# Rescheduling of the adaptive-norm preparation inside the projection waves, and of the RG-LRU block steps inside the merge

A Trainium2 kernel in raw Bass, reviewed for correctness before it was run.

## The reference

~~~python
import math
import jax, jax.numpy as jnp
from jax import lax
import numpy as np
D_MODEL = 4096
BATCH = 1
SEQ = 256
DEPTH = 1
CHUNK = 64
Q_BLOCK = 128
HEAD_DIM = 128
ATTN_WIDTH = D_MODEL // 2
ATTN_HEADS = ATTN_WIDTH // HEAD_DIM
RNN_WIDTH = D_MODEL // 2
RNN_BLOCKS = 16
RNN_BLOCK_DIM = RNN_WIDTH // RNN_BLOCKS
CONV_W = 4
RG_C = 8.0
N_BRANCH = 2
EPS = 1e-6
IN_SPLITS = (ATTN_WIDTH, ATTN_WIDTH, ATTN_WIDTH, ATTN_WIDTH, ATTN_HEADS, RNN_WIDTH, RNN_WIDTH)
IN_COLS = sum(IN_SPLITS)
kernel_name = "hybrid_fox_rglru_gated_merge"
def _rms(xf, eps=EPS):
    return xf * lax.rsqrt(jnp.mean(jnp.square(xf), axis=-1, keepdims=True) + eps)
def _split_cols(p):
    idx = np.cumsum(IN_SPLITS)[:-1].tolist()
    return jnp.split(p, idx, axis=-1)
def _forgetting_attention(q, k, v, log_f):
    B, H, S, Dh = q.shape
    n_blocks = S // Q_BLOCK
    scale = 1.0 / math.sqrt(Dh)
    F = jnp.cumsum(log_f, axis=-1)
    k_pos = jnp.arange(S)
    def block(i):
        start = i * Q_BLOCK
        q_blk = lax.dynamic_slice_in_dim(q, start, Q_BLOCK, axis=2)
        F_q = lax.dynamic_slice_in_dim(F, start, Q_BLOCK, axis=2)
        s = jnp.einsum('bhqd,bhkd->bhqk', q_blk, k) * scale
        s = s + (F_q[..., :, None] - F[..., None, :])
        q_pos = start + jnp.arange(Q_BLOCK)
        mask = q_pos[:, None] >= k_pos[None, :]
        s = jnp.where(mask, s, jnp.float32(-1e30))
        p = jax.nn.softmax(s, axis=-1)
        return jnp.einsum('bhqk,bhkd->bhqd', p, v)
    out = lax.map(block, jnp.arange(n_blocks))
    out = jnp.transpose(out, (1, 2, 0, 3, 4)).reshape(B, H, S, Dh)
    return out
def _causal_depthwise_conv(x, w, b):
    S = x.shape[1]
    xp = jnp.pad(x, ((0, 0), (CONV_W - 1, 0), (0, 0)))
    out = b
    for tap in range(CONV_W):
        out = out + xp[:, tap:tap + S, :] * w[tap]
    return out
def _rg_lru(xr, w_rg_a, b_rg_a, w_rg_x, b_rg_x, lru_lambda):
    B, S, W = xr.shape
    xb = xr.reshape(B, S, RNN_BLOCKS, RNN_BLOCK_DIM)
    r = jax.nn.sigmoid(jnp.einsum('bsnd,nde->bsne', xb, w_rg_a).reshape(B, S, W) + b_rg_a)
    i = jax.nn.sigmoid(jnp.einsum('bsnd,nde->bsne', xb, w_rg_x).reshape(B, S, W) + b_rg_x)
    log_a = -RG_C * r * jax.nn.softplus(-lru_lambda)
    a = jnp.exp(log_a)
    mult = jnp.sqrt(-jnp.expm1(2.0 * log_a))
    bx = mult * (i * xr)
    def combine(left, right):
        a_l, b_l = left
        a_r, b_r = right
        return a_l * a_r, a_r * b_l + b_r
    _, h = lax.associative_scan(combine, (a, bx), axis=1)
    return h
def setup_inputs(seed: int = 0) -> dict:
    key = jax.random.key(seed)
    ks = jax.random.split(key, 24)
    D = D_MODEL
    f32 = jnp.float32
    nrm = lambda k, shape, s: jax.random.normal(k, shape, f32) * s
    x = nrm(ks[0], (BATCH, SEQ, D), 1.0)
    c = nrm(ks[1], (BATCH, D), 1.0)
    w_ada = nrm(ks[2], (D, 3 * D), 0.5 * D ** -0.5)
    b_ada = nrm(ks[3], (3 * D,), 0.02)
    norm_w = 1.0 + nrm(ks[4], (D,), 0.02)
    w_in = nrm(ks[5], (D, IN_COLS), D ** -0.5)
    b_f = 3.0 + nrm(ks[6], (ATTN_HEADS,), 0.5)
    q_norm_w = 1.0 + nrm(ks[7], (HEAD_DIM,), 0.02)
    k_norm_w = 1.0 + nrm(ks[8], (HEAD_DIM,), 0.02)
    conv_w = nrm(ks[9], (CONV_W, RNN_WIDTH), CONV_W ** -0.5)
    conv_b = nrm(ks[10], (RNN_WIDTH,), 0.02)
    w_rg_a = nrm(ks[11], (RNN_BLOCKS, RNN_BLOCK_DIM, RNN_BLOCK_DIM), RNN_BLOCK_DIM ** -0.5)
    b_rg_a = nrm(ks[12], (RNN_WIDTH,), 0.02)
    w_rg_x = nrm(ks[13], (RNN_BLOCKS, RNN_BLOCK_DIM, RNN_BLOCK_DIM), RNN_BLOCK_DIM ** -0.5)
    b_rg_x = nrm(ks[14], (RNN_WIDTH,), 0.02)
    a_base = jax.random.uniform(ks[15], (RNN_WIDTH,), f32, 0.9, 0.999)
    sig_l = a_base ** (1.0 / RG_C)
    lru_lambda = jnp.log(sig_l) - jnp.log1p(-sig_l)
    w_br_attn = nrm(ks[16], (ATTN_WIDTH, D), ATTN_WIDTH ** -0.5)
    w_br_rnn = nrm(ks[17], (RNN_WIDTH, D), RNN_WIDTH ** -0.5)
    w_gate = nrm(ks[18], (D, N_BRANCH * D), D ** -0.5)
    b_gate = nrm(ks[19], (N_BRANCH * D,), 0.02)
    w_out = nrm(ks[20], (D, D), D ** -0.5)
    return {"x": x, "c": c, "w_ada": w_ada, "b_ada": b_ada, "norm_w": norm_w,
            "w_in": w_in, "b_f": b_f, "q_norm_w": q_norm_w, "k_norm_w": k_norm_w,
            "conv_w": conv_w, "conv_b": conv_b, "w_rg_a": w_rg_a, "b_rg_a": b_rg_a,
            "w_rg_x": w_rg_x, "b_rg_x": b_rg_x, "lru_lambda": lru_lambda,
            "w_br_attn": w_br_attn, "w_br_rnn": w_br_rnn, "w_gate": w_gate,
            "b_gate": b_gate, "w_out": w_out}
def reference(x, c, w_ada, b_ada, norm_w, w_in, b_f, q_norm_w, k_norm_w, conv_w, conv_b,
              w_rg_a, b_rg_a, w_rg_x, b_rg_x, lru_lambda, w_br_attn, w_br_rnn, w_gate,
              b_gate, w_out):
    dt = x.dtype
    f32 = jnp.float32
    B, S, D = x.shape
    mod = jnp.dot(jax.nn.silu(c.astype(f32)), w_ada.astype(f32)) + b_ada.astype(f32)
    shift, scale, gate_res = jnp.split(mod, 3, axis=-1)
    for _layer in range(DEPTH):
        h = _rms(x.astype(f32)) * norm_w.astype(f32)
        h = (h * (1.0 + scale[:, None, :]) + shift[:, None, :]).astype(dt)
        proj = jnp.einsum('bsd,de->bse', h, w_in)
        q, k, v, z_a, f_logit, x_r, z_r = _split_cols(proj)
        def heads(t):
            return t.reshape(B, S, ATTN_HEADS, HEAD_DIM).transpose(0, 2, 1, 3).astype(f32)
        qh = _rms(heads(q)) * q_norm_w.astype(f32)
        kh = _rms(heads(k)) * k_norm_w.astype(f32)
        vh = heads(v)
        log_f = jax.nn.log_sigmoid(f_logit.astype(f32) + b_f.astype(f32))
        log_f = jnp.transpose(log_f, (0, 2, 1))
        att = _forgetting_attention(qh, kh, vh, log_f)
        att = att.transpose(0, 2, 1, 3).reshape(B, S, ATTN_WIDTH)
        y_a = (att * jax.nn.silu(z_a.astype(f32))).astype(dt)
        y_a = jnp.einsum('bsw,wd->bsd', y_a, w_br_attn)
        xc = _causal_depthwise_conv(x_r.astype(f32), conv_w.astype(f32), conv_b.astype(f32))
        hr = _rg_lru(xc, w_rg_a.astype(f32), b_rg_a.astype(f32), w_rg_x.astype(f32),
                     b_rg_x.astype(f32), lru_lambda.astype(f32))
        y_r = (hr * jax.nn.silu(z_r.astype(f32))).astype(dt)
        y_r = jnp.einsum('bsw,wd->bsd', y_r, w_br_rnn)
        g = jax.nn.sigmoid(jnp.einsum('bsd,de->bse', h, w_gate).astype(f32) + b_gate.astype(f32))
        g_a, g_r = jnp.split(g, N_BRANCH, axis=-1)
        merged = (g_a * y_a.astype(f32) + g_r * y_r.astype(f32)).astype(dt)
        out = jnp.einsum('bsd,de->bse', merged, w_out)
        x = (x.astype(f32) + gate_res[:, None, :] * out.astype(f32)).astype(dt)
    return x
_drawn_inputs = setup_inputs
def setup_inputs(seed=0):
    import zlib
    import numpy as np
    out = dict(_drawn_inputs(seed))
    spreads = {}
    factors = {'b_ada': 3.884,
     'norm_w': 8.0,
     'b_f': 6.715,
     'q_norm_w': 8.0,
     'k_norm_w': 8.0,
     'conv_b': 6.569,
     'w_rg_a': 2.871,
     'b_rg_a': 64.0,
     'b_rg_x': 41.322,
     'b_gate': 21.846}
    for name, (base, spread) in spreads.items():
        noise = np.random.default_rng([zlib.crc32(name.encode()), seed]).standard_normal(out[name].shape)
        drawn = base * np.exp(spread * noise) if base else spread * noise
        out[name] = __import__('jax').numpy.asarray(drawn.astype(out[name].dtype))
    for name, factor in factors.items():
        out[name] = (out[name] * factor).astype(out[name].dtype)
    return out
~~~

## The kernel before

This version passed the check below.

Parts that the change does not touch are left out, as marked.

~~~python
from contextlib import ExitStack
import concourse.bass as bass
from concourse import mybir
F32 = mybir.dt.float32
F32R = mybir.dt.float32r
ALU = mybir.AluOpType
ACT = mybir.ActivationFunctionType
AX = mybir.AxisListType
ds = bass.ds
P = 128
D = 4096
SEQ = 256
NT = SEQ // P
KT = D // P
HEADS = 16
WIDTH = HEADS * P
BLOCKS = WIDTH // P
TAPS = 4
EPS = 1e-6
CW = 512
UK = 2
UROWS = UK * P
BPJ = CW // P
LAND = 4
PARTS = 2
ACCS = 2
WAVES = 4
HALVES = 2
JPB = 10
WU = D // WAVES // UROWS
GU = D // UROWS
RU = WIDTH // UROWS
CH = D // CW
XR_COL = 4 * WIDTH + HEADS
ZR_COL = XR_COL + WIDTH
BODY = JPB * WU
# ... lines 37 to 44 left out
K_BLK, V_BLK, ZA_BLK, XR_BLK, ZR_BLK = 16, 32, 48, 64, 80
ADA_T = D // P
LOG1P_TERMS = 7
FREE = 1
class Steps:
    def __init__(self, eng, sem):
        self.eng, self.sem, self.base, self.n = eng, sem, 0, 0
        self.last = None
    def did(self, instruction, sem=None, value=None):
        if sem is None:
            self.n += 1
# ... lines 56 to 70 left out
def build(nc, x, c, w_ada, b_ada, norm_w, w_in, b_f, q_norm_w, k_norm_w, conv_w, conv_b,
# ... lines 72 to 74 left out
    with ctx:
# ... lines 76 to 84 left out
        def psum(name, shape):
            return ctx.enter_context(nc.psum_tensor(name, shape, F32))
        def sem(name):
            return ctx.enter_context(nc.semaphore(name))
        KB = 1024
# ... lines 90 to 127 left out
        K = KB
# ... lines 129 to 181 left out
        xs_rdy, xs_t, colsum, mod_rdy = sem("xs_rdy"), sem("xs_t"), sem("colsum"), sem("mod_rdy")
        h_mod, h_rnd, h_rdy = sem("h_mod"), sem("h_rnd"), sem("h_rdy")
        wf_hi, wf_rdy, f_done = sem("wf_hi"), sem("wf_rdy"), sem("f_done")
        lf_in, lf_e = sem("lf_in"), sem("lf_e")
# ... lines 186 to 194 left out
        wrg_in, xz_rdy, xz_t, tap0, xc_rdy, rg_done = (sem("wrg_in"), sem("xz_rdy"), sem("xz_t"),
                                                       sem("tap0"), sem("xc_rdy"), sem("rg_done"))
        ri_rdy, m2_rdy, mult_rdy, hh_rdy, yr_h, yr_rdy = (sem("ri_rdy"), sem("m2_rdy"),
                                                          sem("mult_rdy"), sem("hh_rdy"),
                                                          sem("yr_h"), sem("yr_rdy"))
        racc_rdy, rsum, rg_rdy, rbias_in = sem("racc_rdy"), sem("rsum"), sem("rg_rdy"), sem("rbias_in")
        res_landed = [sem(f"res_landed{i}") for i in range(LAND)]
        mt_t, mt_h, mt_rdy = sem("mt_t"), sem("mt_h"), sem("mt_rdy")
        xo_in = [sem(f"xo_in{i}") for i in range(2)]
        out_rdy = sem("out_rdy")
        stored = [sem(f"stored{i}") for i in range(2)]
        rows = lambda w: w.rearrange("(k p) n -> p k n", p=P)
        w_in_v, w_gate_v, w_out_v = rows(w_in), rows(w_gate), rows(w_out)
        w_ba_v, w_br_v = rows(w_br_attn), rows(w_br_rnn)
        ada_v = w_ada.rearrange("(p t) (s n) -> p t s n", t=ADA_T, s=3)
        x_v = x.rearrange("b (t p) n -> p (b t) n", p=P)
        y_v = y.rearrange("b (t p) n -> p (b t) n", p=P)
        block = ctx.enter_context(nc.Block())
        heads_at = heads_plan()
        BLK_AT = lambda i: 1 + 12 * i
        wf_thrice = wf[:].unsqueeze(2).to_broadcast([P, KT, 3, HEADS])
        def landed_at(n0, u):
            return (n0 + (u - u % LAND)) * (16 // LAND) + 16
        def mt_ps(k):
            return ps_t[:].rearrange("p a b c d -> p (a b) c d")
        @block.gpsimd
        def _(pool):
            pool.memset(ident[:], 0.0).then_inc(consts, 1)
            pool.memset(mask[:], 0.0).then_inc(consts, 1)
            pool.memset(ones[:], 1.0).then_inc(consts, 1)
            pool.wait_ge(consts, 3)
            pool.affine_select(out=ident[:], in_=ident[:], compare_op=ALU.not_equal, fill=1.0,
                               base=0, pattern=[[-1, P]], channel_multiplier=1).then_inc(consts, 1)
            pool.affine_select(out=mask[:], in_=mask[:], compare_op=ALU.is_ge, fill=-1e30,
                               base=0, pattern=[[-1, P]], channel_multiplier=1).then_inc(consts, 1)
        @block.sync
        def _(sp_):
            def load(n0, u, src):
                sp_.wait_ge(split_done, n0 + u + 1)
                sp_.dma_start(land[:, u % LAND], src).then_inc(landed[u % LAND], 16)
            def load_ada(hg, t):
                sp_.wait_ge(ada_used, 32 * hg + t + 1)
                sp_.dma_start(ada_land[:, t % LAND],
                              ada_v[:, t, 0:2, ds(hg * CW, CW)]).then_inc(ada_landed[t % LAND], 16)
            def load_xs(hg):
                if not isinstance(hg, int) or hg > 0:
                    sp_.wait_ge(xs_t, hg)
                sp_.dma_start(xs[:], x_v[:, :, ds(hg * CW, CW)]).then_inc(xs_in, 16)
            one = lambda v: v.rearrange("(a b) -> a b", b=P)
            sp_.dma_start(cvec[:], c.rearrange("b (p t) -> (b p) t", t=ADA_T)).then_inc(c_in, 16)
            for t in range(LAND):
                load_ada(0, t)
            sp_.dma_start(raw1[0:64, :], one(b_ada)[0:64, :]).then_inc(small_in, 16)
            sp_.dma_start(raw1[64:96, :], one(norm_w)).then_inc(small_in, 16)
# ... lines 249 to 254 left out
            sp_.dma_start(raw2[112:128, :], one(lru_lambda)).then_inc(small_in, 16)
            sp_.wait_ge(cleared, 1)
            sp_.dma_start(bf_col[0:16, :], b_f.rearrange("(a b) -> a b", b=1)).then_inc(small_in, 16)
            sp_.dma_start(bf_col[32:48, :], b_f.rearrange("(a b) -> a b", b=1)).then_inc(small_in, 16)
            for t in range(NT):
                sp_.dma_start(x_full[:, t, :], x_v[:, t, :]).then_inc(x_in, 16)
            for hg in range(2):
                load_xs(hg)
                for t in range(ADA_T):
                    if hg > 0 or t >= LAND:
                        load_ada(hg, t)
            def wave_body(g, b, ada):
                n0 = (g * 2 + b) * BODY
                hg = g * 2 + b + 2
                for i in range(JPB):
                    col = (b * 8 + i) * CW if i < 8 else (b * 2 + i - 8) * CW + XR_COL
                    for u in range(WU):
                        load(n0, i * WU + u, w_in_v[:, ds(g * WU * UK + u * UK, UK), ds(col, CW)])
                        if ada and i < 8:
                            load_ada(hg, i * WU + u)
                    if ada and i == 0:
                        load_xs(hg)
            with sp_.Fori(0, WAVES - 1) as g:
                with sp_.Fori(0, HALVES) as b:
                    wave_body(g, b, True)
            sp_.wait_ge(ada_used, 256 + LAND)
            sp_.dma_start(wf[:], w_in_v[:, :, 4 * WIDTH:XR_COL]).then_inc(wf_in, 16)
            with sp_.Fori(0, HALVES) as b:
                wave_body(WAVES - 1, b, False)
            with sp_.Fori(0, 2) as it:
                for i in range(2):
                    for u in range(GU):
                        load(N_HEADS0 + it * 2 * GU, i * GU + u,
                             w_in_v[:, u * UK:(u + 1) * UK, ds((it * 2 + i) * CW + ZR_COL, CW)])
            b_gate_v = b_gate.rearrange("(a n) -> a n", a=1)
            b_ada_v = b_ada.rearrange("(a n) -> a n", a=1)
            def merge(cc, r):
                n0 = (N_MR0 if r else N_MA0) + cc * (GU + RU)
                col = sp_.snap(cc * CW)
                for u in range(GU + RU):
                    if u < GU:
                        load(n0, u, w_gate_v[:, u * UK:(u + 1) * UK, ds(col + r * D, CW)])
                    else:
                        src = w_br_v if r else w_ba_v
                        v = u - GU
                        load(n0, u, src[:, v * UK:(v + 1) * UK,
                                        ds((cc + 1) * CW - CW if r and v == 0 else col, CW)])
                    if u == 6:
                        sp_.wait_ge(ya_rdy, HEADS)
                        sp_.wait_ge(gate_used, (CH + 2 * cc if r else cc) + FREE)
                        for t in range(NT):
                            sp_.dma_start(gate[:, t], b_gate_v[:, ds(cc * CW + r * D, CW)]
                                          .to_broadcast([P, CW])).then_inc(bias_in, 16)
                    if not r and u in (3, 15):
                        i = u // 12
                        sp_.wait_ge(ya_rdy, HEADS)
                        n = cc * 2 + i
                        sp_.wait_ge(rg_done, n + FREE)
                        sp_.dma_start(wrg[:, 0], w_rg_a[n]).then_inc(wrg_in, 16)
                        sp_.dma_start(wrg[:, 1], w_rg_x[n]).then_inc(wrg_in, 16)
# ... lines 315 to 320 left out
                    if r and u == 8:
                        sp_.wait_ge(yr_rdy, BLOCKS)
                        sp_.wait_ge(rg_rdy, cc + FREE)
                        sp_.dma_start(rbias[:], b_ada_v[:, ds(2 * D + cc * CW, CW)].to_broadcast([P, CW])
                                      ).then_inc(rbias_in, 16)
# ... lines 326 to 355 left out
        def _(act):
            st = Steps(act, act_step)
            def hi(n0, u):
                act.wait_ge(landed[u % LAND], landed_at(n0, u))
                act.wait_ge(hi_used, n0 + u + 1)
                if not (isinstance(n0, int) and n0 + u < 2):
                    act.wait_ge(split_done, n0 + u + LAND - PARTS + 1)
                act.activation(w_hi[:, u % PARTS], land[:, u % LAND], ACT.Copy).then_inc(hi_rdy, 1)
            def prep_scale(hg):
                act.wait_ge(xs_in, hg * 16 + 16)
                for t in range(NT):
                    act.activation(xs[:, t], xs[:, t], ACT.Copy, scale=rstd[:, t:t + 1]).then_inc(xs_rdy, 1)
            def prep_mod(hg, kks):
                if kks[0] == 0:
                    act.wait_ge(xs_t, hg + 1)
                    act.wait_ge(mod_rdy, hg + 1)
                    act.wait_ge(h_rdy, hg)
                for kk in kks:
                    act.activation(hmod[:, kk], ps_t[:, kk // 2, kk % 2], ACT.Identity,
# ... lines 375 to 384 left out
                act.activation(x_full[:, t], x_full[:, t], ACT.Square, accum_out=mx[:, t:t + 1]
                               ).then_inc(ss_rdy, 1)
            act.wait_ge(ms_rdy, 1)
            act.activation(mx[:], mx[:], ACT.Sqrt).then_inc(rt_rdy, 1)
            act.wait_ge(rstd_rdy, 1)
            for hg in range(2):
                prep_scale(hg)
                prep_mod(hg, range(4))
                prep_round(hg)
            def wave_body(g, b, ada):
                n0 = (g * 2 + b) * BODY
                hg = g * 2 + b + 2
                for i in range(JPB):
                    for u in range(WU):
                        hi(n0, i * WU + u)
                        if ada:
                            if (i, u) == (4, 0):
                                prep_scale(hg)
                            if (i, u) == (8, 3):
                                prep_mod(hg, (0, 1))
                            if (i, u) == (9, 0):
                                prep_mod(hg, (2, 3))
                            if (i, u) == (9, 1):
                                prep_round(hg)
                        elif isinstance(b, int):
                            if b == 0 and (i, u) == (0, 1):
                                act.wait_ge(wf_in, 16)
                                act.activation(wf_parts[:, :, 0], wf_thrice, ACT.Copy).then_inc(wf_hi, 1)
                            if b == 0 and (i, u) == (8, 2):
                                act.wait_ge(lf_in, 1)
                                act.activation(lt[:, 1], lt[:, 0], ACT.Exp, scale=-1.0).then_inc(lf_e, 1)
                            if b == 0 and 1 <= i < 9 and u == 3:
                                act.wait_ge(acc_free, n0 // BODY * JPB + i + ACCS)
                                for k in range(BPJ):
                                    for t in range(NT):
                                        if i > 1 or k or t:
                                            act.wait_ge(stat, ((i - 1) * BPJ + k) * NT + t)
                                        blk_no = (i - 1) * BPJ + k
                                        act.activation(junk[:], store[:, blk_no, t], ACT.Square,
                                                       accum_out=rqk[:, blk_no, t:t + 1]).then_inc(stat, 1)
                            if b == 1 and (i, u) == (0, 3):
# ... lines 426 to 462 left out
            def heads_body(it, first):
                n0 = N_HEADS0 + it * 2 * GU
                for u in range(2 * GU):
                    hi(n0, u)
                    if u == 17 or (u == 1 and not first):
                        zr_sig(it * 2 + (0 if u == 17 else -1), 0 if u == 17 else 1)
                    for step, i in heads_at.get(u - 2, []):
                        head_step(step, it * 8 + i)
            heads_body(0, True)
            heads_body(1, False)
            def rg_step(off, n):
                if off == -1:
                    act.wait_ge(yr_rdy, n)
                    act.activation(xz[:].rearrange("p s t d -> p s (t d)"), xz_src(n), ACT.Copy
                                   ).then_inc(xz_rdy, 1)
                if off == 2:
                    act.wait_ge(xz_t, n + 1)
                    act.activation(xc[:], rt[:, 0:2].rearrange("p a b -> p (a b)"), ACT.Identity,
                                   bias=prm[:, ds(n + 64, 1)], scale=prm[:, ds(n + 48, 1)]).then_inc(tap0, 1)
                if off == 5:
                    act.wait_ge(rg_done, n + 1 + FREE)
                    act.activation(ri[:, 0], ps_g[:, 0], ACT.Sigmoid, bias=prm[:, ds(n + 80, 1)]
                                   ).then_inc(ri_rdy, 1)
                    act.activation(ri[:, 1], ps_g[:, 1], ACT.Sigmoid, bias=prm[:, ds(n + 96, 1)]
                                   ).then_inc(ri_rdy, 1)
                    act.wait_ge(ri_rdy, n * 4 + 1 + FREE)
                    act.activation(th[:], ri[:, 0], ACT.Tanh, scale=sp[:, 0, ds(n, 1)]).then_inc(ri_rdy, 1)
                    act.activation(av[:], ri[:, 0], ACT.Exp, scale=sp[:, 1, ds(n, 1)]).then_inc(ri_rdy, 1)
                if off == 7:
                    act.wait_ge(m2_rdy, n + 1)
                    act.activation(bx[:], bx[:], ACT.Sqrt, scale=2.0).then_inc(mult_rdy, 1)
                if off == 9:
                    act.wait_ge(hh_rdy, n + 1 + FREE)
                    act.activation(yr_hi[:, ds(n, 1)].rearrange("p a t d -> p (a t d)"), hh[:], ACT.Copy
                                   ).then_inc(yr_h, 1)
            def xz_src(n):
                pair = store[:, XR_BLK:ZR_BLK + BLOCKS].rearrange("p (s b) t d -> p s b (t d)", s=2)
                return pair[:, :, ds(n, 1), :].rearrange("p s b e -> p (s b) e")
            def merge(cc, r, prev_zr):
                n0 = (N_MR0 if r else N_MA0) + cc * (GU + RU)
                for u in range(GU + RU):
                    hi(n0, u)
                    if prev_zr and u == 1:
                        zr_sig(3, 1)
                    if u == GU + 2:
                        act.wait_ge(gate_sum, cc + r * CH + 1 + FREE)
                        act.activation(gate[:], gate[:], ACT.Sigmoid).then_inc(gate_rdy, 1)
                    if not r:
                        for i in range(2):
                            rg_step(u - BLK_AT(i), cc * 2 + i)
# ... lines 513 to 521 left out
            for u in range(GU + RU):
                hi(n0, u)
                if u == GU + 2:
                    act.wait_ge(gate_sum, 2 * CH + FREE)
                    act.activation(gate[:], gate[:], ACT.Sigmoid).then_inc(gate_rdy, 1)
                if u >= GU + 2:
# ... lines 528 to 539 left out
        def _(dve):
            st = Steps(dve, dve_step)
            def lo(n0, u):
                dve.wait_ge(hi_rdy, n0 + u + 1)
                dve.wait_ge(unit_done, n0 + u + 1)
                dve.tensor_tensor(w_lo[:, u % PARTS], land[:, u % LAND], w_hi[:, u % PARTS].bitcast(F32),
                                  ALU.subtract).then_inc(split_done, 1)
            def ada(hg, t):
                dve.wait_ge(ada_landed[t % LAND], hg * 128 + (t // LAND + 1) * 16)
                flat = acc[:].rearrange("p s n -> p (s n)")
# ... lines 550 to 568 left out
            def prep_lo(hg):
                dve.wait_ge(h_rnd, hg + 1)
                dve.tensor_tensor(h_lo[:, ds(hg * 4, 4)], hmod[:], h_hi[:, ds(hg * 4, 4)].bitcast(F32),
                                  ALU.subtract).then_inc(h_rdy, 1)
            def log1p_exp(t):
                def op(f, *a):
# ... lines 575 to 607 left out
            def softplus():
# ... lines 609 to 613 left out
                st.sync()
                st.did(dve.tensor_scalar(sp[:, 0], spt[:, 5], 8.0, None, ALU.mult))
                st.did(dve.tensor_scalar(sp[:, 1], spt[:, 5], -8.0, None, ALU.mult))
            for hg in range(2):
                for t in range(ADA_T):
                    ada(hg, t)
                    if hg == 0 and t == 7:
                        params()
# ... lines 622 to 631 left out
            def job_view(p):
                return ps_acc[:, p].rearrange("p t (b d) -> p b t d", d=P)
            def add_partial(job, n_end, par, first_block, copy=False):
                dve.wait_ge(unit_done, n_end + PARTS)
                dve.wait_ge(acc_free, job + ACCS)
                part = store[:, ds(first_block, BPJ)]
                if copy:
                    dve.tensor_copy(part, job_view(par)).then_inc(acc_free, 1)
                else:
                    dve.tensor_tensor(part, job_view(par), part, ALU.add).then_inc(acc_free, 1)
            def wave_body(g, b, with_ada, first):
                n0 = (g * 2 + b) * BODY
                j0 = (g * 2 + b) * JPB
                hg = g * 2 + b + 2
                for i in range(JPB):
                    for u in range(WU):
                        lo(n0, i * WU + u)
                        if u == 1:
                            if i > 0:
                                k = i - 1
                                blk_no = b * 32 + k * BPJ if k < 8 else b * 8 + XR_BLK + (k - 8) * BPJ
                                add_partial(j0 + k, n0 + i * WU, k % 2, blk_no, isinstance(g, int) and g == 0)
                            elif not first:
                                add_partial(j0 - 1, n0, 1, b * -8 + (XR_BLK + BPJ + 8),
                                            isinstance(g, int) and g == 0)
                        if with_ada and i < 8:
                            ada(hg, i * WU + u)
                        if with_ada and (i, u) == (8, 2):
                            prep_cols(hg)
                        if with_ada and (i, u) == (9, 2):
                            prep_lo(hg)
                        if not with_ada and b == 0 and (i, u) == (0, 2):
                            dve.wait_ge(wf_hi, 1)
                            dve.tensor_tensor(wf_parts[:, :, 1], wf_thrice, wf_parts[:, :, 0].bitcast(F32),
                                              ALU.subtract).then_inc(wf_rdy, 1)
                        if not with_ada and b == 0:
                            if (i, u) == (7, 2):
                                f_abs()
                            if (i, u) == (9, 2):
                                f_scan()
                        if not with_ada and b == 1 and (i, u) == (0, 2):
                            dve.wait_ge(stat, 2 * HEADS * NT)
                            dve.tensor_scalar(rqk[:], rqk[:], 1.0 / P, EPS, ALU.mult, ALU.add).then_inc(stat_ms, 1)
                        if not with_ada and b == 1 and (i, u) == (1, 2):
                            dve.wait_ge(stat_sq, 1)
                            st.did(dve.reciprocal(rqk[:], rqk[:]))
                        if not with_ada and b == 1 and 6 <= i < 10 and u == 0:
                            za_mul(i - 6)
            def f_abs():
# ... lines 681 to 685 left out
                dve.wait_ge(f_done, 1)
                st.did(dve.tensor_scalar(lt[:, 5], bank4[0:48, 0:SEQ], bf_col[0:48, 0:1], None, ALU.add))
                st.sync()
                st.did(dve.scalar_tensor_tensor(lt[:, 0], lt[:, 5], -1.0, lt[:, 5], ALU.mult, ALU.max), lf_in, 1)
            def f_scan():
                dve.wait_ge(lf_e, 1)
                log1p_exp(lambda k: lt[:, k])
                st.did(dve.tensor_scalar(lt[:, 5], lt[:, 5], 0.0, None, ALU.min))
                st.sync()
                st.did(dve.scalar_tensor_tensor(lt[:, 5], lt[:, 2], -2.0, lt[:, 5], ALU.mult, ALU.add))
# ... lines 696 to 714 left out
            def head_pre(h, first):
                if not first:
                    dve.wait_ge(turned, h)
                qk = store[:, 0:2 * HEADS].rearrange("p (s b) t d -> p s b t d", s=2)
# ... lines 719 to 730 left out
            def head_step(step, h):
                if step == "score":
# ... lines 733 to 739 left out
                    st.sync()
                    st.did(dve.tensor_scalar(mx[:], mx[:], -1.0, None, ALU.mult), mx_rdy, h + 1)
                if step == "probs":
                    dve.wait_ge(pr_t, h + 1)
# ... lines 744 to 764 left out
            def heads_body(it, first):
                n0 = N_HEADS0 + it * 2 * GU
                for u in range(2 * GU):
                    lo(n0, u)
                    if first and u == 1:
                        add_partial(J_HEADS0 - 1, N_HEADS0, 1, XR_BLK + 3 * BPJ)
                    if u == 17 or (u == 1 and not first):
                        zr_mul(it * 2 + (0 if u == 17 else -1), 0 if u == 17 else 1)
                    for step, i in heads_at.get(u + 1, []):
                        if step == "turn":
                            head_pre(it * 8 + i, first and i == 0)
                    for step, i in heads_at.get(u, []):
                        if step == "turn":
                            head_f(it * 8 + i)
                    for step, i in heads_at.get(u - 2, []):
                        head_step(step, it * 8 + i)
            heads_body(0, True)
            heads_body(1, False)
            def rg_step(off, n):
                if off == 2:
                    dve.wait_ge(tap0, n + 1)
                    for back in range(1, TAPS):
                        st.did(dve.scalar_tensor_tensor(
                            xc[:, back:], rt[:, 0:2].rearrange("p a b -> p (a b)")[:, :SEQ - back],
                            prm[:, ds(n + 16 * (TAPS - 1 - back), 1)], xc[:, back:], ALU.mult, ALU.add),
                            *((xc_rdy, n + 1) if back == TAPS - 1 else ()))
                        st.sync()
                if off == 5:
                    dve.wait_ge(ri_rdy, n * 4 + 4 + FREE)
                    st.did(dve.tensor_scalar(bx[:], th[:], 1.0, None, ALU.add))
                    st.sync()
                    st.did(dve.reciprocal(bx[:], bx[:]))
                if off == 6:
                    st.sync()
                    dve.scalar_tensor_tensor(bx[:], th[:], 1.3e-35, bx[:], ALU.max, ALU.mult
                                             ).then_inc(m2_rdy, 1)
                if off == 7:
                    dve.wait_ge(mult_rdy, n + 1)
                    for o, a, bb, op in ((bx, bx, ri[:, 1], 0), (bx, bx, xc[:], 0)):
                        st.did(dve.tensor_tensor(o[:], a[:], bb, ALU.mult))
                        st.sync()
                    st.did(dve.tensor_tensor_scan(hh[:], av[:], bx[:], 0.0, ALU.mult, ALU.add))
                    st.sync()
                    st.did(dve.tensor_tensor(hh[:], rt[:, 2:4].rearrange("p a b -> p (a b)"), hh[:],
                                             ALU.mult), hh_rdy, n + 1 + FREE)
                if off == 9:
                    dve.wait_ge(yr_h, n + 1)
                    dve.tensor_tensor(yr_lo[:, ds(n, 1)].rearrange("p a t d -> p (a t d)"), hh[:],
                                      yr_hi[:, ds(n, 1)].rearrange("p a t d -> p (a t d)").bitcast(F32),
                                      ALU.subtract).then_inc(yr_rdy, 1)
            def gate_add(cc, r):
                n0 = (N_MR0 if r else N_MA0) + cc * (GU + RU)
                dve.wait_ge(unit_done, n0 + GU + PARTS)
                dve.wait_ge(bias_in, (cc + r * CH) * 32 + 32)
                st.did(dve.tensor_tensor(gate[:], ps_acc[:, 0], gate[:], ALU.add), gate_sum,
                       cc + r * CH + 1 + FREE)
            def merge_in(cc, r):
                n0 = (N_MR0 if r else N_MA0) + cc * (GU + RU)
                dve.wait_ge(unit_done, n0 + GU + RU + PARTS)
                dve.wait_ge(gate_rdy, cc + r * CH + 1)
                part = merged[:, ds(cc, 1)].rearrange("p a t n -> p (a t) n")
                if r:
                    dve.tensor_tensor(gate[:], ps_acc[:, 1], gate[:], ALU.mult).then_inc(gate_used, 1)
                    dve.wait_ge(gate_used, cc * 2 + CH + 1 + FREE)
                    dve.tensor_tensor(part, part, gate[:], ALU.add).then_inc(gate_used, 1)
                else:
                    dve.tensor_tensor(part, ps_acc[:, 1], gate[:], ALU.mult).then_inc(gate_used, 1)
            def res_sum(cc, v):
                dve.wait_ge(res_landed[v % LAND], cc * 64 + (v // LAND + 1) * 16)
                for k in range(2):
                    t = 2 * v + k
                    src = res_land[:, v % LAND, k]
                    if t == 0:
                        if not isinstance(cc, int) or cc > 0:
                            dve.wait_ge(rsum, cc)
                            dve.wait_ge(rg_rdy, cc + FREE)
                        ins = dve.tensor_scalar(racc[:], src, cvec[:, 0:1], None, ALU.mult)
                    else:
                        st.sync()
                        ins = dve.scalar_tensor_tensor(racc[:], src, cvec[:, t:t + 1], racc[:], ALU.mult,
                                                       ALU.add)
                    if k == 0:
                        st.did(ins)
                    else:
                        st.did(ins, res_used, cc * 16 + v + 1 + LAND)
            def merge(cc, r, prev):
                n0 = (N_MR0 if r else N_MA0) + cc * (GU + RU)
                for u in range(GU + RU):
                    lo(n0, u)
                    if u == 1:
                        prev()
                    if u == GU + 1:
                        gate_add(cc, r)
                    if not r:
                        for i in range(2):
                            rg_step(u - BLK_AT(i), cc * 2 + i)
                    else:
                        if 2 <= u < 22 and (u - 2) % 5 != 4:
                            res_sum(cc, u - 2 - (u - 2) // 5)
# ... lines 864 to 911 left out
            def out_sum(cc, par):
# ... lines 913 to 916 left out
                else:
                    dve.wait_ge(rg_rdy, CH + FREE)
                dve.tensor_tensor(otmp[:], ps_acc[:, par], res_gate[:, ds(cc, 1)].rearrange("p a n -> p (a n)")
                                  .unsqueeze(1).to_broadcast([P, NT, CW]), ALU.mult).then_inc(acc_free, 1)
# ... lines 921 to 942 left out
        def _(pe):
            def unit(n0, u, left_hi, left_lo, par, first, last, acc_at=None):
                if first:
                    for what, count in acc_at:
# ... lines 947 to 961 left out
            def rows_of(hi_, lo_, k0):
                return (lambda kk, t: hi_[:, k0 + kk, t]), (lambda kk, t: lo_[:, k0 + kk, t])
            def prep_turn(hg):
                pe.wait_ge(xs_rdy, hg * 2 + 2)
# ... lines 966 to 985 left out
                prep_turn(hg)
                prep_sum(hg)
            def f_product():
                pe.wait_ge(wf_rdy, 1)
                for k in range(KT):
                    w = [wf_parts[:, k, s].rearrange("p a h -> p (a h)") for s in range(2)]
                    h_parts = [x[:, k].rearrange("p t n -> p (t n)") for x in (h_hi, h_lo)]
                    pe.matmul(bank4[0:48, 0:SEQ], w[0], h_parts[0], start=k == 0, stop=False)
                    pe.matmul(bank4[0:48, 0:SEQ], w[0], h_parts[1], start=False, stop=False)
                    ins = pe.matmul(bank4[0:48, 0:SEQ], w[1], h_parts[0], start=False, stop=k == KT - 1)
                ins.then_inc(f_done, 1)
            def wave_body(g, b, ada):
                n0 = b * BODY + g * 2 * BODY
                j0 = b * JPB + g * 2 * JPB
                hg = b + 2 * g + 2
                for i in range(JPB):
                    for u in range(WU):
                        lh, ll = rows_of(h_hi, h_lo, (g * WU + u) * UK)
                        unit(n0, i * WU + u, lh, ll, i % 2, u == 0, u == WU - 1,
                             ((acc_free, j0 + i + 1),))
                        if ada and (i, u) == (5, 0):
                            prep_turn(hg)
                        if ada and (i, u) == (8, 0):
                            prep_sum(hg)
                        if not ada and isinstance(b, int) and b == 0:
                            if (i, u) == (4, 0):
                                f_product()
            for g in range(WAVES):
                pe.wait_ge(h_rdy, 2 * g + 2)
                if g < WAVES - 1:
                    with pe.Fori(0, HALVES) as b:
                        wave_body(g, b, True)
                else:
                    wave_body(g, 0, False)
                    wave_body(g, 1, False)
            def head_step(step, h):
                if step == "turn":
                    pe.wait_ge(qn_rdy, h * 2 + 2)
                    pe.wait_ge(qkt_rdy, h * 2)
                    for s in range(2):
                        for t in range(NT):
                            ins = pe.transpose(tq[:, s * 2 + t], qn[:, s, t], ident[:])
                    ins.then_inc(turned, 1)
                if step == "score":
                    pe.wait_ge(lr_rdy, h * 2 + 2)
                    pe.wait_ge(qkt_rdy, h * 2 + 2)
                    pe.wait_ge(pr_rdy, h * 2)
# ... lines 1033 to 1067 left out
            def merge(cc, r, last=False):
                n0 = (N_MR0 if r else N_MA0) + cc * (GU + RU)
                b_hi, b_lo = (yr_hi, yr_lo) if r else (ya_hi, ya_lo)
                for u in range(GU + RU):
# ... lines 1072 to 1075 left out
                    else:
                        if u == GU:
                            pe.wait_ge(*((yr_rdy, BLOCKS) if r else (ya_rdy, HEADS)))
                        lh, ll = rows_of(b_hi, b_lo, (u - GU) * UK)
                        unit(n0, u, lh, ll, 1, u == GU, u == GU + RU - 1,
                             ((acc_free, J_MA0 + 2), (gate_used, (CH + 2 * cc if r else cc) + FREE)))
                    for i in range(2):
                        n = cc * 2 + i
                        if not r and u == BLK_AT(i):
                            pe.wait_ge(xz_rdy, n + 1)
                            pe.wait_ge(hh_rdy, n + FREE)
                            for s in range(2):
                                for t in range(NT):
                                    ins = pe.transpose(rt[:, s * 2 + t], xz[:, s, t], ident[:])
                            ins.then_inc(xz_t, 1)
                        if not r and u == BLK_AT(i) + 3:
                            pe.wait_ge(xc_rdy, n + 1)
                            pe.wait_ge(wrg_in, n * 32 + 32)
                            pe.wait_ge(ri_rdy, n * 4 + FREE)
                            for s in range(2):
                                ins = pe.matmul(ps_g[:, s], wrg[:, s], xc[:], start=True, stop=True)
                            ins.then_inc(rg_done, 1)
                    if r and u == 22:
                        pe.wait_ge(res_used, cc * 16 + 16 + LAND)
                        pe.wait_ge(rg_rdy, cc + FREE)
                        pe.matmul(ps_c[:], ones[:], racc[:], start=True, stop=True).then_inc(rsum, 1)
                    if last and GU <= u < GU + CH - 1:
                        mt_turn(u - GU)
            def mt_turn(k):
                pe.wait_ge(mt_rdy, k)
                pe.wait_ge(gate_used, CH + 2 * k + 2 + FREE)
                for kk in range(BPJ):
                    for t in range(NT):
# ... lines 1109 to 1131 left out
_INS = ["x", "c", "w_ada", "b_ada", "norm_w", "w_in", "b_f", "q_norm_w", "k_norm_w", "conv_w", "conv_b",
        "w_rg_a", "b_rg_a", "w_rg_x", "b_rg_x", "lru_lambda", "w_br_attn", "w_br_rnn", "w_gate", "b_gate",
        "w_out"]
def kernel(**inputs):
# ... lines 1136 to 1140 left out
    for name in _INS:
        a = np.ascontiguousarray(inputs[name])
        arrays[f"in_{name}"] = a
        args.append(nc.dram_tensor(f"in_{name}", a.shape, mybir.dt.from_np(a.dtype), kind="ExternalInput").ap())
    out = nc.dram_tensor("out_y", (1, SEQ, D), F32, kind="ExternalOutput").ap()
# ... lines 1146 to 1149 left out
~~~

## The change

The change evens out the side work that runs beside the weight stream. The 32 `w_ada` tiles of a wave body are spread over 36 of its 40 units by `ada_tile`, and the column sum, modulation, rounding and low part move to the last units. TensorE then needs only the first half of a wave's rows of `h` to start the wave, and waits for the second half before the unit that reads it. In the merge, the RG-LRU exponential moves one unit after the tanh, and the square root, scan and output split move one unit later, so that engines wait less on each other.

~~~diff
--- before.py
+++ after.py
@@ -212,8 +212,10 @@
         block = ctx.enter_context(nc.Block())
         heads_at = heads_plan()
         BLK_AT = lambda i: 1 + 12 * i
         wf_thrice = wf[:].unsqueeze(2).to_broadcast([P, KT, 3, HEADS])
+        def ada_tile(u):
+            return u - u // 9 if u < ADA_T * 9 // 8 and u % 9 != 8 else None
         def landed_at(n0, u):
             return (n0 + (u - u % LAND)) * (16 // LAND) + 16
         def mt_ps(k):
             return ps_t[:].rearrange("p a b c d -> p (a b) c d")
@@ -269,10 +271,10 @@
                 for i in range(JPB):
                     col = (b * 8 + i) * CW if i < 8 else (b * 2 + i - 8) * CW + XR_COL
                     for u in range(WU):
                         load(n0, i * WU + u, w_in_v[:, ds(g * WU * UK + u * UK, UK), ds(col, CW)])
-                        if ada and i < 8:
-                            load_ada(hg, i * WU + u)
+                        if ada and ada_tile(i * WU + u) is not None:
+                            load_ada(hg, ada_tile(i * WU + u))
                     if ada and i == 0:
                         load_xs(hg)
             with sp_.Fori(0, WAVES - 1) as g:
                 with sp_.Fori(0, HALVES) as b:
@@ -399,13 +401,10 @@
                         hi(n0, i * WU + u)
                         if ada:
                             if (i, u) == (4, 0):
                                 prep_scale(hg)
-                            if (i, u) == (8, 3):
-                                prep_mod(hg, (0, 1))
-                            if (i, u) == (9, 0):
-                                prep_mod(hg, (2, 3))
-                            if (i, u) == (9, 1):
+                            if (i, u) == (9, 3):
+                                prep_mod(hg, range(4))
                                 prep_round(hg)
                         elif isinstance(b, int):
                             if b == 0 and (i, u) == (0, 1):
                                 act.wait_ge(wf_in, 16)
@@ -486,13 +485,14 @@
                     act.activation(ri[:, 1], ps_g[:, 1], ACT.Sigmoid, bias=prm[:, ds(n + 96, 1)]
                                    ).then_inc(ri_rdy, 1)
                     act.wait_ge(ri_rdy, n * 4 + 1 + FREE)
                     act.activation(th[:], ri[:, 0], ACT.Tanh, scale=sp[:, 0, ds(n, 1)]).then_inc(ri_rdy, 1)
+                if off == 6:
                     act.activation(av[:], ri[:, 0], ACT.Exp, scale=sp[:, 1, ds(n, 1)]).then_inc(ri_rdy, 1)
-                if off == 7:
+                if off == 8:
                     act.wait_ge(m2_rdy, n + 1)
                     act.activation(bx[:], bx[:], ACT.Sqrt, scale=2.0).then_inc(mult_rdy, 1)
-                if off == 9:
+                if off == 10:
                     act.wait_ge(hh_rdy, n + 1 + FREE)
                     act.activation(yr_hi[:, ds(n, 1)].rearrange("p a t d -> p (a t d)"), hh[:], ACT.Copy
                                    ).then_inc(yr_h, 1)
             def xz_src(n):
@@ -653,13 +653,13 @@
                                 add_partial(j0 + k, n0 + i * WU, k % 2, blk_no, isinstance(g, int) and g == 0)
                             elif not first:
                                 add_partial(j0 - 1, n0, 1, b * -8 + (XR_BLK + BPJ + 8),
                                             isinstance(g, int) and g == 0)
-                        if with_ada and i < 8:
-                            ada(hg, i * WU + u)
-                        if with_ada and (i, u) == (8, 2):
+                        if with_ada and ada_tile(i * WU + u) is not None:
+                            ada(hg, ada_tile(i * WU + u))
+                        if with_ada and (i, u) == (9, 2):
                             prep_cols(hg)
-                        if with_ada and (i, u) == (9, 2):
+                        if with_ada and (i, u) == (9, 3):
                             prep_lo(hg)
                         if not with_ada and b == 0 and (i, u) == (0, 2):
                             dve.wait_ge(wf_hi, 1)
                             dve.tensor_tensor(wf_parts[:, :, 1], wf_thrice, wf_parts[:, :, 0].bitcast(F32),
@@ -789,26 +789,27 @@
                             prm[:, ds(n + 16 * (TAPS - 1 - back), 1)], xc[:, back:], ALU.mult, ALU.add),
                             *((xc_rdy, n + 1) if back == TAPS - 1 else ()))
                         st.sync()
                 if off == 5:
-                    dve.wait_ge(ri_rdy, n * 4 + 4 + FREE)
+                    dve.wait_ge(ri_rdy, n * 4 + 3 + FREE)
                     st.did(dve.tensor_scalar(bx[:], th[:], 1.0, None, ALU.add))
                     st.sync()
                     st.did(dve.reciprocal(bx[:], bx[:]))
                 if off == 6:
                     st.sync()
                     dve.scalar_tensor_tensor(bx[:], th[:], 1.3e-35, bx[:], ALU.max, ALU.mult
                                              ).then_inc(m2_rdy, 1)
-                if off == 7:
+                if off == 8:
                     dve.wait_ge(mult_rdy, n + 1)
+                    dve.wait_ge(ri_rdy, n * 4 + 4 + FREE)
                     for o, a, bb, op in ((bx, bx, ri[:, 1], 0), (bx, bx, xc[:], 0)):
                         st.did(dve.tensor_tensor(o[:], a[:], bb, ALU.mult))
                         st.sync()
                     st.did(dve.tensor_tensor_scan(hh[:], av[:], bx[:], 0.0, ALU.mult, ALU.add))
                     st.sync()
                     st.did(dve.tensor_tensor(hh[:], rt[:, 2:4].rearrange("p a b -> p (a b)"), hh[:],
                                              ALU.mult), hh_rdy, n + 1 + FREE)
-                if off == 9:
+                if off == 10:
                     dve.wait_ge(yr_h, n + 1)
                     dve.tensor_tensor(yr_lo[:, ds(n, 1)].rearrange("p a t d -> p (a t d)"), hh[:],
                                       yr_hi[:, ds(n, 1)].rearrange("p a t d -> p (a t d)").bitcast(F32),
                                       ALU.subtract).then_inc(yr_rdy, 1)
@@ -1000,19 +1001,21 @@
                 hg = b + 2 * g + 2
                 for i in range(JPB):
                     for u in range(WU):
                         lh, ll = rows_of(h_hi, h_lo, (g * WU + u) * UK)
+                        if (i, u) == (0, WU // 2):
+                            pe.wait_ge(h_rdy, 2 * g + 2)
                         unit(n0, i * WU + u, lh, ll, i % 2, u == 0, u == WU - 1,
                              ((acc_free, j0 + i + 1),))
                         if ada and (i, u) == (5, 0):
                             prep_turn(hg)
-                        if ada and (i, u) == (8, 0):
+                        if ada and (i, u) == (9, 0):
                             prep_sum(hg)
                         if not ada and isinstance(b, int) and b == 0:
                             if (i, u) == (4, 0):
                                 f_product()
             for g in range(WAVES):
-                pe.wait_ge(h_rdy, 2 * g + 2)
+                pe.wait_ge(h_rdy, 2 * g + 1)
                 if g < WAVES - 1:
                     with pe.Fori(0, HALVES) as b:
                         wave_body(g, b, True)
                 else:
~~~

## The check

The check is the build for the chip, then a run in the instruction-level simulator with its race detector on. The run must end, and the outputs must be finite and agree with the reference within bounds. The ways it can end:

A. it passes
B. a data race: two accesses to the same memory (SBUF, PSUM or DRAM) that nothing orders, a PSUM bank conflict among them
C. a semaphore race: a wait that different increments can meet, or an increment or clear that is not ordered with a wait and can change what the wait sees
D. deadlock or hang: instructions wait on each other for ever, whether the build finds the cycle, the simulator stops, or the run times out
E. NaN or inf turns up in an output or on the way
F. wrong values: finite, but they differ from the reference by more than the check allows
G. a read of memory that was never written or still holds another tile's data, or an access out of bounds
H. the build refuses the kernel: no space, an operand or instruction that the hardware rules do not allow, or a check of the builder such as low-precision accumulation
I. the chip stops the program with an error

## The review, before the run

**Tile map.** `WU` is 4, `JPB` is 10 and a body has 40 units. `ada_tile` is None at u = 8, 17, 26, 35 and from 36 on. Elsewhere it gives 0..7, 8..15, 16..23, 24..31, with tile 31 at u = 34. SP and VectorE call the same function, so loads and uses keep one order. Each slot still gets 8 DMAs per `hg`, which matches the 128 in `hg * 128 + ...`. `load_ada` for tile t needs tile t-4 used, and that tile sits at least four units earlier. For t = 0 of the next `hg` it is tile 28, at unit 31. No cycle.

**End of a wave body.**
- `prep_sum` follows PE unit 36. VectorE's tile 31 is at unit 34, before the `lo(36)` that unit 36 needs.
- `prep_cols` follows `lo(38)`, which needs units up to 36 done. PE issues `prep_sum` directly after unit 36.
- ScalarE runs `prep_mod` and `prep_round` after `hi(39)`, which needs `lo(37)`. `mod_rdy` comes from VectorE's unit 38.
- `prep_lo` follows `lo(39)` and waits `h_rnd`. ScalarE has passed `hi(39)` by then.

Nothing here waits on a later unit. `prep_mod(hg, range(4))` followed by `prep_round(hg)` is the prologue's own sequence.

**Reuse across bodies.** `acc` is overwritten by the next body's tile 0, after `prep_cols` on the same engine. `hmod` is guarded by `act.wait_ge(h_rdy, hg)`. `ps_t` is rewritten after PE waits `xs_rdy`, whose increments follow the previous `prep_mod` on ScalarE.

**`h` readiness.** Unit u of wave g reads k-tiles 8g+2u and 8g+2u+1. Units 0 and 1 therefore use group 2g, covered by `pe.wait_ge(h_rdy, 2 * g + 1)`. Units 2 and 3 use group 2g+1, covered by the new wait of 2g+2 before unit (0, 2). Wave 3 waits for 7 and then 8, and there are exactly 8 increments, all from VectorE. `f_product` comes at unit 16, after the wait for 8.

**RG-LRU.** `GU + RU` is 24 and `BLK_AT(1)` is 13, so off 10 falls at u = 23, the last unit. All 16 increments of `yr_rdy` still happen.
- `ri_rdy` gets 3 increments at off 5 and the fourth at off 6. VectorE waits `n * 4 + 3 + FREE` before reading `th`.
- VectorE waits `n * 4 + 4 + FREE` at off 8 before the scan reads `av`, so the moved Exp is ordered.
- Exp's input `ri[:, 0]` was already awaited on ScalarE at off 5.
- `bx` passes by `m2_rdy` and `mult_rdy`, both now met at off 8.
- `hh` passes by `hh_rdy` and `yr_h`, and `rt` is kept by PE's `hh_rdy` wait.
- Reuse of `av`, `th`, `ri` and `hh` by the next block stays behind `act.wait_ge(yr_rdy, n)`. Within a merge, off 10 of the first block is at u = 11 and off -1 of the second at u = 12.
- Across merges, ScalarE at u = 0 waits for VectorE's u = 23, which needs only units up to 21. No cycle.
- The `st.sync()` at off 6 still follows the reciprocal of off 5. `gate_add` at u = 17 comes before off 5 of the second block at u = 18.

**Least trusted place.** This is the turn from wave 2 to wave 3, because the memory map is not shown. SP starts the `wf` load after load 39 and `ada_used` of 260. Load 39 implies only unit 33 done, so `prep_sum`, formerly before that point, may now still be reading `acc`.

ScalarE writes `wf_parts` after `hi(1)`, which implies `lo(39)` but no longer `prep_lo`, so a `wf_parts` over `hmod` would race. `wf` takes 2 KiB and `wf_parts` 12 KiB, 14 in all against 16 KiB of `ada_land`. The wait `sp_.wait_ge(ada_used, 256 + LAND)` is the guard for `ada_land`. With that placement both are ordered, `wf_parts` through `wf_in`.

**Numerics and build.** The arithmetic, its order, shapes and dtypes are unchanged, and no new instruction form appears.

Chances: A 86%, B 7%, C 1%, D 3%, E 0.5%, F 1.5%, G 0.5%, H 0.3%, I 0.2%.

Forecast: A.

## The result

The version passed the check.

## Which parts matter

Each of these was run through the same check:

- the change without its part at lines 793 to 803 (from `dve.wait_ge(ri_rdy, n * 4 + 4 + FREE)`) of the kernel before: passed the check
- the change without its part at lines 810 to 1004 (from `if off == 9:`) of the kernel before: passed the check
- the change without its part at lines 1008 to 1014 (from `if ada and (i, u) == (8, 0):`) of the kernel before: passed the check

## Why

The version passed, and so did three runs with a part left out. The reasons below are read from the printed code; where a run decides, it is named.

**Reads of `h` by TensorE.** Wave g reads k-tiles 8g to 8g+7, two groups of four. Units 0 and 1 use group 2g, behind `pe.wait_ge(h_rdy, 2 * g + 1)`. Units 2 and 3 use group 2g+1, behind the inserted `pe.wait_ge(h_rdy, 2 * g + 2)`.

The second listed part, up to line 1004, covers that inserted wait and VectorE's move from off 9 to off 10. Without it, and with the entry wait still at 2g+1, the check passed. So, as far as the race detector sees, the inserted wait is not the only thing that orders these reads.

The likely other order is VectorE's queue. From wave 1 on, any `lo` of wave g stands after `prep_lo` of the body before it, and `prep_lo` itself waits `h_rnd`. A unit that multiplies `w_lo` must wait for its `lo`, but the waits inside `unit` are left out, so this is not proved. If it holds, wave g cannot get through its first unit before both groups are ready, and the lower entry wait gains little.

**`prep_sum` against the spread tiles.** `ada_tile` puts tile 31 at unit 34, since 34 - 34 // 9 is 31. `prep_sum` now follows unit 36. The run without the last part put it back after unit 32, with the entry wait back at 2g+2, and passed.

Counting shows how close that is. `lo(34)` waits `unit_done` for unit 32, which TensorE finishes before the old `prep_sum`, so VectorE still reaches tile 31. Had tile 31 been at unit 35, `lo(35)` would need unit 33. TensorE would be standing in `prep_sum` ahead of unit 33, and if `prep_sum` waits for tile 31 the two would hang (not run).

**`av` and the moved Exp.** `ri_rdy` takes four increments a block, all from ScalarE in order. VectorE waits for three before reading `th`, and for `n * 4 + 4 + FREE` before the scan reads `av`.

The run without the first part left VectorE waiting for all four at off 5 and for `mult_rdy` at off 7, while ScalarE supplied them at off 6 and off 8. It passed. Besides its waits on `landed` and `hi_used`, `hi` of a unit needs only the `lo` two units back, so ScalarE can run one unit past a waiting VectorE.

Dropping the wait for four at off 8 might also stay ordered, because the Sqrt behind `mult_rdy` follows Exp in ScalarE's queue, but that this covers Exp's write is not shown (not run).

**The last step of a block.** `GU + RU` is 24 and `BLK_AT(1)` is 13, so off 10 of the second block is at u = 23, the last unit. Moving it to off 11 would ask for u = 24, which no merge has. That `yr_rdy` increment would vanish, and ScalarE's `act.wait_ge(yr_rdy, n)` at the next merge would wait for ever (not run).

**Not settled.** The memory map and the bodies of `prep_sum`, `prep_cols` and `unit` are left out. The pass shows no race was reported at the turn from wave 2 to wave 3, but not which buffers share space there. No run removed the `ada_tile` spread or ScalarE's moves, and none removed two of the listed parts together.

## On a chip

The pass does not show whether the new placement is faster on a chip, or how close the Sqrt, Tanh, Exp and Sigmoid results come there. The Trainium skill's page "ScalarE: Activation LUTs" says these are table fits generated to budgets from 4 ULP for tanh to 65536 ULP for sqrt, and that changing table set costs about 2.7 µs; whether the simulator models either is not shown.

## The review in hindsight

The forecast was right. The steps that decided it were the unit counts: tile 31 at unit 34 before `prep_sum` after unit 36, off 10 of the second block at u = 23, and the `ri_rdy` wait split into three and four.

The step on `h` is right but leaves something out: "Units 2 and 3 use group 2g+1, covered by the new wait of 2g+2 before unit (0, 2)." It names this wait alone as the guard. The run without the part that holds it passed. The printed order of `prep_lo` before the next body's first `lo` on VectorE points to a second guard, and also casts doubt on the stated gain of starting a wave on half its rows.

The review also did not count how much room the new `prep_sum` place has. The old place still passed in the run without the last part, by the count above with no unit to spare.

## What to carry to other kernels

When side work is moved along a software pipeline, write down the unit of every producer and consumer and compare it with how far each engine may run ahead. Here a step on one engine could wait for a step one unit later on another, because the pipeline's own waits look two units back. Check that the last shifted step still falls inside the loop, since a step past the end silently loses its increment. When a wait is loosened, look also for what the other queues already order: a clean simulator run without the new wait suggests a second guard, but that guard must be found in the code before the wait is left out.
